# A change to a kernel

A Trainium2 kernel in raw Bass. Each change is traced through the code before it is run; then its result is given, and at the end why.

## The inputs

From the reference program:

~~~python
D_MODEL = 1024
BATCH = 1
SEQ = 256
DEPTH = 2
EPS = 1e-6
HEAD_DIM = 64
ROPE_THETA = 10000.0
BLOCK = 128
SWA_HEADS = 8
SWA_KV_HEADS = 2
SWA_WINDOW = BLOCK
DSA_HEADS = 8
DSA_KV_HEADS = 2
IDX_HEADS = 4
IDX_DIM = 64
DSA_TOPK = 256
RET_HEADS = 4
RET_KEY_DIM = 64
RET_VAL_DIM = 128
RET_CHUNK = 128
POOL_WINDOWS = (2, 4, 8, 16)
POOL_GROUP_DIM = 128
N_BRANCH = 4
BRANCH_WIDTH = 512
MEM_LEN = 256
X_HEADS = 4
X_HEAD_DIM = D_MODEL // X_HEADS
D_FF = (7 * D_MODEL) // 2
N_EXPERTS = 8
TOP_K = 2
IN_SIZES = (
    SWA_HEADS * HEAD_DIM, SWA_KV_HEADS * HEAD_DIM, SWA_KV_HEADS * HEAD_DIM,
    DSA_HEADS * HEAD_DIM, DSA_KV_HEADS * HEAD_DIM, DSA_KV_HEADS * HEAD_DIM,
    IDX_HEADS * IDX_DIM, IDX_DIM, IDX_HEADS,
    RET_HEADS * RET_KEY_DIM, RET_HEADS * RET_KEY_DIM, RET_HEADS * RET_VAL_DIM, RET_HEADS * RET_VAL_DIM,
    len(POOL_WINDOWS) * POOL_GROUP_DIM,
    N_BRANCH * D_MODEL,
)
D_IN = sum(IN_SIZES)
kernel_name = "hybrid_gated_parallel_mixer_block"
def setup_inputs(seed: int = 0) -> dict:
    key = jax.random.key(seed)
    ks = jax.random.split(key, 24)
    f32 = jnp.float32
    n_dense = (DEPTH + 1) // 2
    n_moe = DEPTH // 2
    n_pool = len(POOL_WINDOWS)
    xw = X_HEADS * X_HEAD_DIM
    def dense(k, shape, fan_in):
        return jax.random.normal(k, shape, f32) * (fan_in ** -0.5)
    def gain(k, shape, scale=0.02):
        return 1.0 + scale * jax.random.normal(k, shape, f32)
    return {
        "x": jax.random.normal(ks[0], (BATCH, SEQ, D_MODEL), f32),
        "mem": jax.random.normal(ks[1], (BATCH, MEM_LEN, D_MODEL), f32),
        "positions": jnp.arange(SEQ, dtype=jnp.int32)[None, :]
        + jax.random.randint(ks[2], (BATCH, 1), 0, 1024, dtype=jnp.int32),
        "norm_mix": gain(ks[3], (DEPTH, D_MODEL)),
        "w_in": dense(ks[4], (DEPTH, D_MODEL, D_IN), D_MODEL),
        "attn_sink": 0.5 * jax.random.normal(ks[5], (DEPTH, SWA_HEADS), f32),
        "w_branch": dense(ks[6], (DEPTH, N_BRANCH, BRANCH_WIDTH, D_MODEL), BRANCH_WIDTH),
        "w_out": dense(ks[7], (DEPTH, D_MODEL, D_MODEL), D_MODEL),
        "pool_w": dense(ks[8], (DEPTH, n_pool, POOL_GROUP_DIM, POOL_GROUP_DIM), POOL_GROUP_DIM),
        "pool_scale": gain(ks[9], (DEPTH, n_pool * POOL_GROUP_DIM), 0.1),
        "norm_cross": gain(ks[10], (DEPTH, D_MODEL)),
        "norm_mem": gain(ks[11], (DEPTH, D_MODEL)),
        "w_xq": dense(ks[12], (DEPTH, D_MODEL, xw), D_MODEL),
        "w_xkv": dense(ks[13], (DEPTH, D_MODEL, 2 * xw), D_MODEL),
        "w_xo": dense(ks[14], (DEPTH, xw, D_MODEL), xw),
        "norm_ffn": gain(ks[15], (DEPTH, D_MODEL)),
        "dense_w_gu": dense(ks[16], (n_dense, D_MODEL, 2 * D_FF), D_MODEL),
        "dense_w_down": dense(ks[17], (n_dense, D_FF, D_MODEL), D_FF),
        "router_w": dense(ks[18], (n_moe, D_MODEL, N_EXPERTS), D_MODEL),
        "moe_w_gu": dense(ks[19], (n_moe, N_EXPERTS, D_MODEL, 2 * D_FF), D_MODEL),
        "moe_w_down": dense(ks[20], (n_moe, N_EXPERTS, D_FF, D_MODEL), D_FF),
        "norm_final": gain(ks[21], (D_MODEL,)),
    }
def setup_inputs(seed=0):
    import zlib
    import numpy as np
    out = dict(_drawn_inputs(seed))
    spreads = {}
    factors = {'attn_sink': 4.372, 'norm_cross': 2.667, 'norm_final': 2.747}
    for name, (base, spread) in spreads.items():
        noise = np.random.default_rng([zlib.crc32(name.encode()), seed]).standard_normal(out[name].shape)
        drawn = base * np.exp(spread * noise) if base else spread * noise
        out[name] = __import__('jax').numpy.asarray(drawn.astype(out[name].dtype))
    for name, factor in factors.items():
        out[name] = (out[name] * factor).astype(out[name].dtype)
    return out
~~~

## The kernel

This version passes the check below. Parts that the changes do not touch are left out, as marked.

~~~python
import math
from contextlib import ExitStack
import numpy as np
import concourse.bass as bass
from concourse import mybir
F32 = mybir.dt.float32
F32R = mybir.dt.float32r
I32 = mybir.dt.int32
U32 = mybir.dt.uint32
ALU = mybir.AluOpType
ACT = mybir.ActivationFunctionType
AX = mybir.AxisListType
P = 128
EPS = 1e-6
# ... lines 15 to 30 left out
CAP = 96
GROUP = 32
GROUPS_X = CAP // GROUP
STRIPS = P // GROUP
ROUTE_IDS = 6
# ... lines 36 to 41 stand in the diff
CYCLE = 6
LEAD = 5
RING = 36864
UNIT = 512
# ... lines 46 to 50 left out
class Chunk:
    def __init__(self, name, ktiles, n, parity):
        self.name, self.ktiles, self.n, self.parity = name, ktiles, n, parity
        self.blocks = ktiles // 4
        self.numbers = [None] * self.blocks
def plan_chunks():
# ... lines 57 to 59 left out
        for half in range(2):
# ... lines 61 to 67 left out
    for c in chunks:
# ... lines 69 to 71 left out
        elif c.name not in ("idx", "xo1"):
            order += [(c, i) for i in range(c.blocks)]
# ... lines 74 to 81 left out
class Signal:
    def __init__(self, sem, steps):
        self.sem, self.steps = sem, list(steps)
    def at(self, turn, step):
        return turn * len(self.steps) + (self.steps.index(step) + 1)
# ... lines 87 to 92 left out
    pieces, freed_by, before, at = [], [], [], 0
# ... lines 94 to 96 left out
        for o, step in enumerate(job):
# ... lines 98 to 128 left out
def build(nc, x_in, mem_in, positions, norm_mix, w_in, attn_sink, w_branch, w_out, pool_w, pool_scale,
          norm_cross, norm_mem, w_xq, w_xkv, w_xo, norm_ffn, dense_w_gu, dense_w_down, router_w,
          moe_w_gu, moe_w_down, norm_final, out):
    DEPTH, D = norm_mix.shape
    T = x_in.shape[1]
    NT = T // P
    KD = D // P
    E, F = moe_w_down.shape[1], moe_w_down.shape[2]
    UNITS = F // UNIT
    JOBS_MAX = E + ROUTE_IDS
    assert NT == 2 and KD == 8 and UNITS == 7 and E == 8 and DEPTH == 2
# ... lines 140 to 142 left out
    JOB = plan_job()
    PIECES, FREED_BY = plan_ring(JOB, E)
    SPARE_PIECES, SPARE_FREED_BY = plan_spare(JOB)
# ... lines 146 to 155 left out
    with ctx:
        def sb(name, shape, dt=F32):
            return ctx.enter_context(nc.sbuf_tensor(name, shape, dt))
# ... lines 159 to 162 left out
        def sem(name):
            return ctx.enter_context(nc.semaphore(name))
        x = sb("x", [P, NT, D])
        tok, tok_low = sb_shared("tok", [P, NT, D], "tok_low", [P, NT * D])
# ... lines 167 to 185 left out
        ident = sb("ident", [P, P])
# ... lines 187 to 197 left out
        rw = sb("rw", [P, KD, 8])
        pos_i = sb("pos_i", [P, NT], I32)
        pos_f = sb("pos_f", [P, NT])
# ... lines 201 to 206 stand in the diff
        rs_ffn = sb("rs_ffn", [P, NT])
        rs_mem = sb("rs_mem", [P, NT])
        rs_scores = rs_mem
# ... lines 210 to 234 left out
        q_tok = view(area_b, 0, NT, D)
        k_tok = view(area_a, 0, NT, D)
        v_tok = o_buf[:, :, :, :].rearrange("p a t n -> p (a t n)").rearrange("p (t n) -> p t n", t=NT)
        decayed = tok[:, :, :].rearrange("p t d -> p (t d)")[:, 0:1536].rearrange("p (h n) -> p h n", h=4)
        xs_scores = view(area_a, 0, NT, 4, T)
        turned_sums = view(area_a, 0, 2, 2, T)
        mem_junk = view(heads_t[:, :, :].rearrange("p a t -> p (a t)"), 0, NT, D)
        kT_hi, qT_hi = view(heads_low, 0, 8, T), view(heads_low, 8 * T, 8, T)
        kT_lo, qT_lo = view(tok_low, 0, 8, T), view(rvg_low, 0, 8, T)
        v_hi = view(o_low, 0, NT, D)
# ... lines 245 to 247 left out
        merged = tok
# ... lines 249 to 257 left out
        quartered = tok[:, :, :].rearrange("p t (b q i) -> p t q b i", b=KD, q=STRIPS)
# ... lines 259 to 261 left out
        final_gain = got
# ... lines 263 to 265 left out
        gained = flat_heads[:, 0:1024]
# ... lines 267 to 272 left out
        hidden0_t = view(memT[:, :, :].rearrange("p k n -> p (k n)"), 0, GROUPS_X, slab(0) // GROUP, GROUP)
        hidden1_t = view(rvg[:, :, :, :].rearrange("p a t n -> p (a t n)"), 0, GROUPS_X, slab(1) // GROUP, GROUP)
# ... lines 275 to 277 left out
        route_i = sb("route_i", [P, E + ROUTE_IDS + 1], I32)
        N_MORE = E + ROUTE_IDS
# ... lines 280 to 288 left out
        bank = [ctx.enter_context(nc.psum_tensor(f"bank{i}", [P, 512], F32)) for i in range(8)]
        gate_banks, up_banks = (bank[0:2], bank[2:4], bank[4:6]), (bank[6:8], bank[0:2], bank[2:4])
        down_banks, row_banks, pick_bank = bank[4:6], bank[6:8], bank[0]
        first_gather = [bank[4][:, 0:256], bank[5][:, 0:256], bank[6][:, 0:256], bank[7][:, 256:512]]
        logits, earlier_members = bank[7][:, 0:16], bank[7][:, 64:66]
        placed, members_of = bank[7][:, 80:96], bank[7][:, 96:112]
        def acc(c, t):
            return bank[2 * c.parity + t]
        def small(layer, name):
            return bank[4 + small_bank[layer][name]]
# ... lines 299 to 316 left out
        expert_landed = [sem(f"expert_landed{i}") for i in range(len(JOB))]
# ... lines 318 to 320 left out
        small_full = Signal(sem("small_full"), [f"{l} {s}" for l in range(DEPTH) for s in SMALL[l]])
        bank_free = [Signal(sem(f"bank_free{b}"), [f"{l} {s}" for l in range(DEPTH) for s in SMALL[l] if small_bank[l][s] == b])
                     for b in range(4)]
        acc_free = [Signal(sem(f"acc_free{q}"), [c.name for c in CHUNKS if c.parity == q and c.name not in ("bq", "aq", "rqk")]) for q in range(2)]
# ... lines 325 to 329 left out
        setup_free = sem("setup_free")
        norm_names = ["mix", "cross", "ffn"]
        norm_act = Signal(sem("norm_act"), [f"{n} {s}" for n in norm_names for s in ("sq", "root")])
        norm_dve = Signal(sem("norm_dve"), [f"{n} {s}" for n in norm_names for s in ("sq", "inv")])
# ... lines 334 to 341 stand in the diff
                                        "tB0", "tB1", "mem 0", "mem 2", "mem 4", "mem 6", "m0", "m1", "m2", "m3"]
                        + [f"c{i}" for i in range(4)]
                        + ["xp00", "xp10", "xt0", "xt1", "xp01", "xp11", "xt2", "xt3"] + [f"f{i}" for i in range(4)])
        values_hi = Signal(sem("values_hi"), ["xkv2", "xkv3"])
        mem_split = Signal(sem("mem_split"), ["0", "2", "4", "6"])
        mem_scaled = sem("mem_scaled")
        turned_hi = Signal(sem("turned_hi"), TURNED)
        turned_lo = Signal(sem("turned_lo"), TURNED)
        mem_turned = Signal(sem("mem_turned"), ["w0", "w1", "w2", "w3"])
        ROPE_CHUNKS = ["idx", "bq", "kv", "aq", "rqk"]
        rope_mult = Signal(sem("rope_mult"), [f"{c}{t}" for c in ROPE_CHUNKS for t in range(NT)])
        rope_add = Signal(sem("rope_add"), [f"{c}{t}" for c in ROPE_CHUNKS for t in range(NT)])
        weigh = Signal(sem("weigh"), [f"{t} head{h}" for t in range(NT) for h in range(4)])
        rank = Signal(sem("rank"), [f"{t} {s}" for t in range(NT) for s in
# ... lines 356 to 358 left out
        soft_dve = {g: Signal(sem(f"soft_dve_{g}"), ["max", "sunk", "shift", "sink shift", "total", "inv"]
                              if g[0] == "a" else ["max", "shift", "inv"]) for g in GROUPS}
        soft_normed = sem("soft_normed")
        branch_split = Signal(sem("branch_split"), ["A", "B"])
        soft_act = {g: Signal(sem(f"soft_act_{g}"), ["exp"] + (["sink exp"] if g[0] == "a" else [])) for g in GROUPS}
        ret_act = Signal(sem("ret_act"), ["squares", "root"])
        ret_dve = Signal(sem("ret_dve"), ["inv"])
        up_added = Signal(sem("up_added"), [f"{b}{h}" for b in "CAB" for h in range(2)])
        xsoft_dve = Signal(sem("xsoft_dve"), [f"{s}{i}" for i in range(2) for s in ("max", "shift0", "shift", "inv", "normed")])
        dense_tr = Signal(sem("dense_tr"), ["tr"])
        dense_silu = Signal(sem("dense_silu"), ["silu"])
        dense_hid = Signal(sem("dense_hid"), ["hid"])
        dense_hi = Signal(sem("dense_hi"), ["hi"])
        dense_lo = Signal(sem("dense_lo"), ["lo"])
        dense_acc = Signal(sem("dense_acc"), ["half0", "half1"])
        units = [str(v) for v in range(XUNITS)]
        ffn_silu = Signal(sem("ffn_silu"), [str(g) for g in range(GROUPS_X)])
        ffn_hid = Signal(sem("ffn_hid"), units)
        ffn_tr = Signal(sem("ffn_tr"), units)
# ... lines 378 to 388 left out
        pick_copied = sem("pick_copied")
        tables_ready = sem("tables_ready")
        x_gathered = sem("x_gathered")
        first_gathered_full = sem("first_gathered_full")
# ... lines 393 to 399 stand in the diff
        groups_full = sem("groups_full")
        groups_copied = sem("groups_copied")
        first_rows = sem("first_rows")
        route_dve = sem("route_dve")
# ... lines 404 to 413 left out
        def expert_pieces(j, o):
            return PIECES[j][o] if isinstance(j, int) and j < E else SPARE_PIECES[o]
        def by_row(j, o):
            return isinstance(j, int) and j == E - 1 and o >= len(JOB) - BY_ROW
        def row_landed(o, n):
            return final_row_landed[len(JOB) - 1 - o][n]
# ... lines 420 to 424 left out
        def expert_in(j, o):
            if isinstance(j, int) and j < E:
                return 16 * sum(transfers(i, o) for i in range(j + 1))
            return j * 16 + 16 * (sum(transfers(i, o) for i in range(E)) - (E - 1))
# ... lines 429 to 437 left out
        def expert_done(j, o):
            return j * len(JOB) + o + 1
        def rows_of(strip):
            return slice(strip * GROUP, (strip + 1) * GROUP)
# ... lines 442 to 456 left out
        def chunk_source(name, i, layer):
            rows = slice(i * 512, (i + 1) * 512)
# ... lines 459 to 526 left out
        def _(sp):
# ... lines 528 to 532 left out
            def load_expert(e, o, j):
                if not isinstance(j, int):
                    if SPARE_FREED_BY[o] is None:
                        sp.wait_ge(expert_used, expert_done(j - 1, len(JOB) - 1))
# ... lines 537 to 546 left out
                if by_row(j, o):
                    for n in range(ROWS):
                        to = ring_at(j, o, n * D)
                        sp.dma_start(ring[:, to:to + D], expert_source(e, o)[:, n * D:(n + 1) * D]).then_inc(row_landed(o, n), 16)
# ... lines 551 to 613 left out
            n_more = sp.value_load(route_i[0:1, N_MORE:N_MORE + 1], min_val=0, max_val=ROUTE_IDS)
# ... lines 615 to 619 left out
            sp.wait_ge(x_scaled, n_more + (E - 1))
            sp.nop()
            sp.dma_start(final_gain, norm_final.rearrange("(a d) -> a d", a=1).broadcast_to([P, D])).then_inc(final_landed, 16)
            for half in range(2):
                cols = slice(half * 512, (half + 1) * 512)
                sp.wait_ge(final_rows, 1 + half)
                sp.dma_start(out[0, 0:P, cols], tok[:, 0, cols]).then_inc(stored, 16)
            sp.wait_ge(last_rows, 1)
            sp.dma_start(out[0, P:T, 0:512], tok[:, 1, 0:512]).then_inc(stored, 16)
# ... lines 629 to 731 left out
        def _(act):
# ... lines 733 to 748 left out
            def square_sum(src, junk, own, turn, step):
                act.activation(junk[:, 0, :], src[:, 0, :], ACT.Square, accum_out=ss[:, 0:1]).then_inc(own.sem, 1)
                act.wait_ge(own.sem, own.at(turn, step))
            def root_of_mean(own, other, turn, step):
                act.wait_ge(other.sem, other.at(turn, step))
                act.activation(rt[:, :], ss[:, :], ACT.Sqrt, bias=eps_sb[:, 0:1], scale=1.0 / D).then_inc(own.sem, 1)
# ... lines 755 to 757 left out
            def split_gain(layer, name, dst, kind, q):
                act.wait_ge(small_full.sem, full_at(layer, name))
                for i, k in enumerate((2 * q, 2 * q + 1)):
                    ins = act.activation(dst[:, 0, k, :], small(layer, name)[:, i * T:(i + 1) * T], ACT.Copy,
                                         scale=gain_at(layer, kind, k))
                ins.then_inc(act_hi.sem, 1)
            def split_pool(layer, i):
                act.wait_ge(small_full.sem, full_at(layer, f"pooly{i}"))
                for j in range(2):
                    g = 2 * i + j
                    ins = act.activation(stat1[:, 0, g, :], small(layer, f"pooly{i}")[:, j * T:(j + 1) * T], ACT.Copy,
                                         scale=gains[:, 64 + 4 * layer + g:65 + 4 * layer + g])
# ... lines 770 to 792 left out
            def evac(layer, c, dst, rs, func=ACT.Copy):
                act.wait_ge(block_used, chunk_at(layer, c.name))
                act.activation(dst[:, 0], acc(c, 0)[:, :], func, scale=rs[:, 0:1])
                act.activation(dst[:, 1], acc(c, 1)[:, :], func, scale=rs[:, 1:2]).then_inc(acc_free[c.parity].sem, 1)
            def exps(layer, g):
# ... lines 798 to 800 left out
                for h in range(8):
                    ins = act.activation(scores[:, h, 0:nk], scores[:, h, 0:nk], ACT.Exp, bias=snm[:, h:h + 1],
                                         scale=0.125, accum_out=ssum[:, h:h + 1])
# ... lines 804 to 807 left out
            def relu(layer, name, lo, nk):
                act.wait_ge(small_full.sem, full_at(layer, name))
                (act.activation(relu_sb[:, lo:4:2, 0:nk],
                                       small(layer, name)[:, 0:2 * nk].rearrange("p (h n) -> p h n", h=2), ACT.Relu,
                                       scale=0.125)).then_inc(bank_sem(layer, name), 1)
# ... lines 813 to 829 left out
            def retention_sums(layer):
                for t in range(NT):
                    act.wait_ge(small_full.sem, full_at(layer, f"ro{t}"))
                    for h in range(4):
                        ins = act.activation(o_buf[:, 0, t, h * P:(h + 1) * P], small(layer, f"ro{t}")[:, h * P:(h + 1) * P], ACT.Square,
                                             accum_out=rss[:, t, h:h + 1])
                ins.then_inc(ret_act.sem, 1)
                act.wait_ge(ret_act.sem, ret_act.at(layer, "squares"))
                act.activation(rrt[:, :, :], rss[:, :, :], ACT.Sqrt, bias=eps_sb[:, 0:1], scale=1.0 / P).then_inc(ret_act.sem, 1)
            def cross_exps(layer, i):
                act.wait_ge(xsoft_dve.sem, xsoft_dve.at(layer, f"shift{i}"))
                for t in range(NT):
# ... lines 842 to 845 left out
                    ins.then_inc(bank_sem(layer, f"xs{t}{i}"), 1)
# ... lines 847 to 863 left out
            def first_layer_extras(name, i):
                if (name, i) == ("kv", 0):
# ... lines 866 to 870 left out
                    for h in range(4):
                        lg = float(np.log1p(-np.float32(2.0 ** (-5.0 - h))))
                        act.activation(decay[:, h, :], sel_mask[:, 0:T].bitcast(I32), ACT.Exp, scale=lg).then_inc(trig_step, 1)
                elif (name, i) == ("pu", 1):
                    act.wait_ge(trig_dve, TRIG_REDUCED)
                    act.activation(sin1[:, :, :], red, ACT.Sin).then_inc(trig_step, 1)
                    act.activation(nsin1[:, :, :], red, ACT.Sin, scale=-1.0).then_inc(trig_step, 1)
# ... lines 878 to 886 left out
            def work(layer, name, i):
# ... lines 888 to 1005 left out
                elif at == ("xo1", 1):
# ... lines 1007 to 1009 left out
                    else:
# ... lines 1011 to 1015 left out
                        act.activation(part_logits[:, :], bank[0][:, 0:T], ACT.Copy).then_inc(groups_copied, 1)
                        root_of_mean(norm_act, norm_dve, layer, "ffn sq")
            def router_rows(name, q):
                act.wait_ge(small_full.sem, full_at(1, name))
                for i, k in enumerate((2 * q, 2 * q + 1)):
                    ins = act.activation(feed_t[:, k, :], small(1, name)[:, i * T:(i + 1) * T], ACT.Copy,
                                         scale=gain_at(1, "ffn", k))
# ... lines 1023 to 1050 left out
            def expert_silu(j, first):
                act.wait_ge(expert_used, expert_done(j, U0 - 1))
                if not first:
                    act.wait_ge(ffn_tr.sem, ffn_tr.at(j - 1, "1"))
# ... lines 1055 to 1066 left out
            def expert_job(j, first, last=False):
                expert_silu(j, first)
                if last:
                    act.activation(rrt[:, 0, 0:1], eps_sb[:, :], ACT.Sqrt)
                act.wait_ge(rows_full, j + 1)
                if not last:
                    act.activation(got[:, 0:512], row_banks[0][:, :], ACT.Copy)
                    act.activation(got[:, 512:768], row_banks[1][:, 0:256], ACT.Copy).then_inc(rows_copied, 1)
                act.wait_ge(pick_turned, j + 1)
                act.activation(turned_pick, pick_bank[:, :].rearrange("p (b t) -> p b t", b=2), ACT.Copy).then_inc(pick_copied, 1)
                act.wait_ge(expert_used, expert_done(j, len(JOB) - 1))
                act.activation(y_sb[:, 0, :], down_banks[0][:, :], ACT.Copy).then_inc(y_copied_act, 1)
# ... lines 1079 to 1088 left out
            act.activation(rrt[:, 0, 0:1], eps_sb[:, :], ACT.Copy)
# ... lines 1090 to 1118 left out
            act.activation(tok[:, 0, :], x[:, 0, :], ACT.Copy, scale=rs_ffn[:, 0:1])
            act.activation(tok[:, 1, :], x[:, 1, :], ACT.Copy, scale=rs_ffn[:, 1:2]).then_inc(tokens_act, 1)
# ... lines 1121 to 1123 left out
            act.activation(rt_exp, rt_diff, ACT.Exp).then_inc(route_act, 1)
            expert_job(0, True)
            act.wait_ge(routed, 1)
            n_jobs = act.value_load(route_i[0:1, N_MORE:N_MORE + 1], min_val=0, max_val=ROUTE_IDS) + E
# ... lines 1128 to 1144 stand in the diff
        @block.vector
        def _(dve):
            def lo(b, width=UNIT):
                dve.wait_ge(hi_done, number(b) + 1)
# ... lines 1149 to 1155 left out
            def square_sum(src, junk, own):
                dve.scalar_tensor_tensor(out=junk[:, 1, :], in0=src[:, 1, :], scalar=1.0, in1=src[:, 1, :],
                                                op0=ALU.mult, op1=ALU.mult, accum_out=ss[:, 1:2]).then_inc(own.sem, 1)
# ... lines 1159 to 1161 left out
            def scale_of_sums(rs, own, other, turn, pre):
                dve.wait_ge(other.sem, other.at(turn, f"{pre}root"))
                dve.reciprocal(rs[:, :], rt[:, :]).then_inc(own.sem, 1)
# ... lines 1165 to 1205 left out
            def split_rows(layer, name, k0, t):
                dve.wait_ge(act_hi.sem, act_hi.at(layer, name))
                cols = slice(t * P, (t + 1) * P)
                (dve.tensor_tensor(stat1[:, 1, k0:k0 + 4, cols],
                                          small(layer, name)[:, :].rearrange("p (k n) -> p k n", k=4),
                                          f32_of(stat1[:, 0, k0:k0 + 4, cols]), ALU.subtract)).then_inc(bank_sem(layer, name), 1)
            def split_branch(layer, letter, k0):
                for t in range(NT):
                    cols = slice(t * P, (t + 1) * P)
# ... lines 1215 to 1232 left out
            def rotate(layer, name):
# ... lines 1234 to 1238 left out
                for t in range(NT):
                    if n:
                        dve.wait_ge(rope_add.sem, rope_add.at(layer, f"{ROPE_CHUNKS[n - 1]}{t}"))
                    src, scale = acc(c, t), rs_mix[:, t:t + 1]
# ... lines 1243 to 1297 left out
            def soft_start(layer, g):
                t, sig = int(g[1]), soft_dve[g]
                nk, banks = P * (t + 1), 2 * (t + 1)
# ... lines 1301 to 1333 left out
            def soft_end(layer, g):
# ... lines 1335 to 1341 left out
                dve.reciprocal(sinv[:, :], ssum[:, :]).then_inc(sig.sem, 1)
# ... lines 1343 to 1361 left out
            def retention_normed(layer):
                dve.wait_ge(ret_act.sem, ret_act.at(layer, "root"))
                dve.reciprocal(rrs[:, :, :], rrt[:, :, :]).then_inc(ret_dve.sem, 1)
                dve.wait_ge(ret_dve.sem, ret_dve.at(layer, "inv"))
                dve.wait_ge(acc_free[CH["rg"].parity].sem, acc_free[CH["rg"].parity].at(layer, "rg"))
                for t in range(NT):
                    for h in range(4):
                        cols = slice(h * P, (h + 1) * P)
# ... lines 1370 to 1373 left out
            def gated(layer, name, between=None):
                branch, half, c = name[2], int(name[3]), CH[name]
                cols = slice(half * 512, (half + 1) * 512)
# ... lines 1377 to 1385 left out
                if branch != "D":
                    dve.tensor_tensor(merged[:, :, cols], merged[:, :, cols], gate[:, :, :], ALU.add).then_inc(up_added.sem, 1)
            def residual(layer, name):
# ... lines 1389 to 1391 left out
                for t in range(NT):
# ... lines 1393 to 1396 left out
                    xs = x[:, t, half * 512:(half + 1) * 512]
# ... lines 1398 to 1403 left out
            def cross_start(layer, i):
                for t in range(NT):
                    dve.wait_ge(small_full.sem, full_at(layer, f"xs{t}{i}"))
# ... lines 1407 to 1410 left out
                for t in range(NT):
                    cols = slice(4 * t + 2 * i, 4 * t + 2 * i + 2)
                    dve.tensor_scalar(snm[:, cols], smx[:, cols], rs_scores[:, t:t + 1], -1.0, ALU.mult, ALU.mult
                                      ).then_inc(xsoft_dve.sem, 1)
            def cross_inv(layer, i):
                dve.wait_ge(bank_sem(layer, f"xs1{i}"), emptied_at(layer, f"xs1{i}"))
                dve.reciprocal(of_heads(sinv, i), of_heads(ssum, i)).then_inc(xsoft_dve.sem, 1)
# ... lines 1418 to 1449 left out
            def work_of(layer, name, i):
# ... lines 1451 to 1459 left out
                elif at == ("bq", 0):
                    if layer == 0:
                        dve.wait_ge(mem_landed, 16)
                        scale_of_rows(tok, mem_junk, rs_mem, mem_dve, mem_act, 0, "")
                        for t in range(NT):
                            dve.tensor_scalar(tok[:, t, :], tok[:, t, :], rs_mem[:, t:t + 1], None, ALU.mult).then_inc(mem_scaled, 1)
# ... lines 1466 to 1581 left out
                elif at == ("xo0", 1):
                    residual(layer, "xo0")
                    if layer:
                        dve.wait_ge(acc_free[CH["xo0"].parity].sem, acc_free[CH["xo0"].parity].at(layer, "xo0"))
                        dve.tensor_reduce(group_sum, ident[:, :].rearrange("p (g e) -> p e g", g=4)[:, 0:8, :], AX.X, ALU.add)
                        dve.memset(bank[0][:, 0:T], 0.0).then_inc(groups_zeroed, 1)
# ... lines 1588 to 1604 left out
            def hidden_split(u, first):
                dve.wait_ge(dense_hi.sem, dense_hi.at(u, "hi"))
                for t in range(NT):
                    cols = slice(t * P, (t + 1) * P)
# ... lines 1609 to 1611 left out
            def dense_work(which, u, i):
# ... lines 1613 to 1628 left out
                if which == "d":
# ... lines 1630 to 1635 left out
                    for t in range(NT):
                        xs = x[:, t, i * 512:(i + 1) * 512]
                        ins = dve.tensor_tensor(xs, xs, bank[4 + 2 * i + t][:, :], ALU.add)
                    ins.then_inc(dense_acc.sem, 1)
            def expert_hidden(j, v, first):
                if v == 0:
                    dve.wait_ge(ffn_silu.sem, ffn_silu.at(j, str(GROUPS_X - 1)))
                    dve.wait_ge(up_halved, j + 1)
                    if not first:
                        dve.wait_ge(ffn_tr.sem, ffn_tr.at(j - 1, "1"))
                else:
                    dve.wait_ge(expert_used, expert_done(j, D0 - 1))
                for g in range(GROUPS_X):
# ... lines 1649 to 1653 left out
            def expert_turned(j, v):
                dve.wait_ge(ffn_hid.sem, ffn_hid.at(j, str(v)))
                for g in range(GROUPS_X):
                    ins = dve.transpose((hidden0_t, hidden1_t)[v][:, g, :, :].rearrange("p m n -> p (m n)"),
                                        x_silu[g][:, v * UNIT:v * UNIT + slab(v)])
                ins.then_inc(ffn_tr.sem, 1)
            def gathered(j):
                dve.wait_ge(rows_copied, j)
                ins = dve.transpose(turned_rows.rearrange("p g k n -> p (g k n)"), got[:, 0:GROUPS_X * 256])
                ins.then_inc(x_gathered, 1)
                dve.wait_ge(x_gathered, j + 1)
                dve.tensor_tensor(x_t, turned_rows, gain_at(1, "ffn", 0, KD).rearrange("p (g k n) -> p g k n", g=1, n=1).broadcast_to(
                    [P, GROUPS_X, KD, GROUP]), ALU.mult).then_inc(x_scaled, 1)
            def first_gathered(q):
                dve.wait_ge(first_gathered_full, q + 1)
                for i, k in enumerate((2 * q, 2 * q + 1)):
                    got_k = first_gather[q][:, i * CAP:(i + 1) * CAP].rearrange("p (g n) -> p g n", g=GROUPS_X)
# ... lines 1671 to 1681 left out
            def scattered(j):
                for i in range(2 * NT):
                    t, half = i // 2, i % 2
                    xs = x[:, t, half * 512:(half + 1) * 512]
                    dve.wait_ge(scatter_full, j * (2 * NT) + (i + 1))
                    dve.tensor_tensor(xs, xs, row_banks[half][:, :], ALU.add).then_inc(scatter_added, 1)
            def expert_job(j, first, last=False):
                if not first:
                    scattered(j - 1)
                picks(j)
                expert_hidden(j, 0, first)
                expert_turned(j, 0)
                expert_hidden(j, 1, first)
                expert_turned(j, 1)
                if not last:
# ... lines 1697 to 1706 stand in the diff
                return rt_area[:, at:at + NT * n].rearrange("p (t e) -> p t e", t=NT)
            top, idx, idx_f = of_tokens(16), of_tokens(32), of_tokens(48)
            first_member, first_place, first_slot = (rt_area[:, a:a + NT] for a in (0, 2, 4))
            member, places, junk = of_tokens(96), of_tokens(144), of_tokens(160)
# ... lines 1711 to 1714 left out
            order_of, numbers = ids[:, 0:E], slots_iota[:, 0:E]
# ... lines 1716 to 1757 left out
            def route_weights():
# ... lines 1759 to 1761 left out
                step(dve.reciprocal(w1, w1))
                step(dve.tensor_tensor(w2, w1, rt_exp, ALU.mult))
            def route_order():
                step(dve.tensor_scalar(keys, numbers, -1.0, float(E - 1), ALU.mult, ALU.add))
# ... lines 1766 to 1834 left out
            dve.tensor_copy(gains[:, 0:16], bank[0][:, 0:16]).then_inc(setup_free, 1)
# ... lines 1836 to 1848 left out
            scale_of_sums(rs_mix, norm_dve, norm_act, 0, "mix ")
# ... lines 1850 to 1870 left out
            dve.sem_inc(x_gathered, 1)
            expert_job(0, True)
            dve.wait_ge(routed, 1)
            n_jobs = dve.value_load(route_i[0:1, N_MORE:N_MORE + 1], min_val=0, max_val=ROUTE_IDS) + E
# ... lines 1875 to 1896 stand in the diff
                x_hi, x_lo = stationary[:, 0, k, cols], stationary[:, 1, k, cols]
                wh, wl = w_hi[:, slot(b), kt, 0:n], low[:, kt, 0:n]
                pe.matmul(dst, x_hi, wh, start=start, stop=False)
                pe.matmul(dst, x_hi, wl, start=False, stop=False)
                return pe.matmul(dst, x_lo, wh, start=False, stop=stop)
            def consume(b, stationary, k0, dsts, n, first, last, low=in_place_lo, between=None, signal_rows=False):
# ... lines 1903 to 1905 left out
                for t, dst in enumerate(dsts):
                    if t and between is not None:
                        between()
                    for kt in range(4):
                        if opening and t == 0:
                            opening_piece(kt)
                        ins = product(dst[:, 0:n], stationary, k0 + kt, slice(t * P, (t + 1) * P), b, low(b), kt, n,
                                      first and kt == 0, last and kt == 3)
# ... lines 1914 to 1933 left out
            def transposes(layer, name, tiles):
                b = opened(layer, name)
                for i, src in enumerate(tiles):
                    ins = pe.transpose(b[:, i * P:(i + 1) * P], src, ident[:, :])
# ... lines 1938 to 1940 left out
            def scores_of(layer, g):
                t, q0, kt_ = int(g[1]), (5 if g[0] == "a" else 0), (4 if g[0] == "a" else 9)
                nk, banks = P * (t + 1), 2 * (t + 1)
                hn = 8 // banks
                for i in range(0, banks, 2):
                    pair = [opened(layer, f"s_{g}_{i + r}") for r in range(2)]
                    for j in range(hn):
                        for r, b in enumerate(pair):
                            h = first_head(g, i + r) + j
                            rows = slice(r * 64, r * 64 + 64)
# ... lines 1951 to 1961 left out
            def outs_of(layer, g):
# ... lines 1963 to 1966 left out
                for k in range(t + 1):
                    for r in range(2):
                        rows = slice(r * 64, r * 64 + 64)
                        first = r * 4 * (t + 1) + k
# ... lines 1971 to 1990 left out
            def pooled(layer):
# ... lines 1992 to 1994 left out
                for i in range(2):
                    b = opened(layer, f"pool{i}")
                    for j in range(2):
                        g, at = 2 * i + j, j * T
                        cols = slice(g * P, (g + 1) * P)
# ... lines 2000 to 2025 left out
            def retention_outs(layer):
                released(layer, "rv")
                for t in range(NT):
                    b = opened(layer, f"ro{t}")
                    for h in range(4):
                        if t == 0:
                            emptied(layer, f"st{h}")
                        cols = slice(h * P, (h + 1) * P)
# ... lines 2034 to 2074 left out
            def last_feed_rows():
                names = ["f2", "f3"]
                banks = [opened(1, name) for name in names]
# ... lines 2078 to 2101 left out
            def after(layer, name, i):
# ... lines 2103 to 2105 left out
                elif at == ("idx", 0) and layer == 0:
                    pe.wait_ge(more_landed, 4 * 16)
                    b = opened(0, "gains")
                    pe.transpose(b[:, 0:56], more_rows, ident[0:56, 0:56]).then_inc(small_full.sem, 1)
# ... lines 2110 to 2181 left out
                    cross_outs(layer, 1)
                elif at == ("xo1", 1) and layer:
                    router_products(0)
                    last_feed_rows()
# ... lines 2186 to 2192 stand in the diff
                              start=True, stop=True)
            def router_products(half):
                if half == 0:
                    pe.wait_ge(inputs_landed, 2 * 16)
# ... lines 2197 to 2200 left out
                for g in range(4):
                    ins = pe.matmul(bank[0][32 * g:32 * g + 8, 0:T], rw[:, 4 * half + g, :], feed_t[:, 4 * half + g, :],
# ... lines 2203 to 2228 left out
            def turned_products(layer, c, b, moving):
                pe.wait_ge(lo_done, number(b) + (1 + SLOTS))
                wh, wl = turned_view(w_hi, b), turned_view(low_in_place, b)
                for k0 in (0, 4):
# ... lines 2233 to 2236 left out
                    for j in range(2):
                        cols = slice(j * P, (j + 1) * P)
                        whole, high = acc(c, j)[:, :].rearrange("p (a n) -> p a n", a=2), acc(c, j)[:, 0:T]
                        steps = [(part, k) for part in ((0, 1) if k0 == 0 else (1, 0)) for k in range(k0, k0 + 4)]
                        for part, k in steps:
                            if part:
                                ins = pe.matmul(high, wl[:, k, cols], moving[:, 0, k, :], start=False, stop=False)
                            else:
                                ins = pe.matmul(whole, wh[:, k, cols], moving[:, 0:2, k, :], start=(k == 0), stop=(k == KD - 1))
# ... lines 2246 to 2295 left out
            def up_products(j, o, g, v):
# ... lines 2297 to 2299 left out
                while b < hi:
# ... lines 2301 to 2303 left out
                    cols = slice((b - 4 * v) * P, (b - 4 * v + n) * P)
# ... lines 2305 to 2332 left out
            def down_products(j, o, groups):
                v, m0 = (0, (o - D0) * ROWS) if o < D1 else (1, (o - D1) * ROWS)
                hidden = (hidden0_t, hidden1_t)[v]
                opens, ends = o == D0, o == len(JOB) - 1
                for n in range(ROWS):
                    if by_row(j, o):
                        pe.wait_ge(row_landed(o, n), 16)
                    for h in range(2):
                        for a in range(2):
                            at = ring_at(j, o, n * D + h * 512)
                            ins = pe.matmul(down_banks[0][rows_of(2 * h + a), :], hidden[:, a, m0 + n, :], ring[:, at:at + 512],
                                            start=(opens and n == 0), stop=(ends and n == ROWS - 1))
                    if groups < GROUPS_X or n % 2 == 0:
                        continue
                    for a in range(2):
                        for h in range(2):
                            at = ring_at(j, o, (n - 1 + a) * D + h * 512)
                            ins = pe.matmul(down_banks[1][rows_of(2 * h + a), :], hidden[:, 2, m0 + n - 1 + a, :], ring[:, at:at + 512],
                                            start=(opens and n == 1), stop=(ends and n == ROWS - 1))
                ins.then_inc(expert_used, 1)
            def expert_ready(j, o, first):
                if o == G0 and not first:
                    pe.wait_ge(x_scaled, j)
                    pe.wait_ge(pick_copied, j)
                elif first and o < U0 and o % 2 == 0:
                    q = o // 2
                    pe.wait_ge(first_x_dve if q % 2 else first_x_act, q // 2 + 1)
                elif first and o == U0:
                    pe.wait_ge(route_dve, ROUTE_COUNTED)
                elif o == U0:
                    pe.wait_ge(scatter_added, j * (2 * NT))
                elif o == D0:
                    pe.wait_ge(ffn_tr.sem, ffn_tr.at(j, "0"))
                    if not first:
                        pe.wait_ge(y_copied_act, j)
                        pe.wait_ge(y_copied_dve, j)
                elif o == D1:
                    pe.wait_ge(ffn_tr.sem, ffn_tr.at(j, "1"))
                if not by_row(j, o):
                    pe.wait_ge(expert_landed[o], expert_in(j, o))
            def gather(q):
                for i, kt in enumerate((2 * q, 2 * q + 1)):
                    for t in range(NT):
                        ins = pe.matmul(first_gather[q][:, i * CAP:(i + 1) * CAP], tok[:, t, kt * P:(kt + 1) * P],
                                        pick[:, t, :], start=(t == 0), stop=(t == NT - 1))
                ins.then_inc(first_gathered_full, 1)
            def rows_of_next(j, groups):
                pe.wait_ge(picks_made, j + 1)
                pe.wait_ge(ffn_hid.sem, ffn_hid.at(j, "1"))
                for g in range(groups):
# ... lines 2383 to 2386 left out
                ins.then_inc(rows_full, 1)
                for b in range(2):
                    for t in range(NT):
# ... lines 2390 to 2401 stand in the diff
                pe.wait_ge(y_copied_act, j + 1)
                pe.wait_ge(y_copied_dve, j + 1)
                pe.wait_ge(pick_copied, j + 1)
# ... lines 2405 to 2413 stand in the diff
                        continue
                    expert_ready(j, o, first)
                    if o < D0:
                        up_block(j, o, groups, first)
                    else:
                        down_products(j, o, groups)
                    if o in SCATTER_AT and not first:
                        t = SCATTER_AT.index(o)
                        if t == 0:
                            outputs_ready(j - 1)
                        else:
                            pe.wait_ge(scatter_added, j * (2 * NT) - 2)
                        scatter(t, row_banks, scatter_full, groups_before)
                    if o == PICKS_AT:
                        rows_of_next(j, groups_next)
# ... lines 2429 to 2431 left out
            pe.transpose(bank[0][:, 0:16], gain_rows, ident[0:16, 0:16]).then_inc(setup_full, 1)
# ... lines 2433 to 2439 left out
                if layer == 0:
                    for step in DENSE:
                        dense_unit_block(*step)
            first_member, member = rt_area[:, 0:NT], rt_area[:, 96:112]
# ... lines 2444 to 2450 stand in the diff
                gather(q)
                if q == 2:
                    pe.wait_ge(route_dve, ROUTE_MEMBER)
                    pe.matmul(placed, triu, member, start=True, stop=True)
                    pe.matmul(members_of, ones, member, start=True, stop=True).then_inc(route_full, 1)
            groups_of = [GROUPS_X - (JOB_ORDER[j] >= E - LIGHT) for j in range(E)] + [GROUPS_X]
            for j in range(E - 1):
# ... lines 2458 to 2469 stand in the diff
        "moe_w_gu", "moe_w_down", "norm_final"]
def kernel(**inputs):
    import numpy as _np
# ... lines 2473 to 2485 left out
~~~

## The check

Each version is built for the chip and then run in the instruction-level simulator with its race detector on. The run must end, and the outputs must be finite and agree with the reference within bounds. A version can fail by a data race, a semaphore race, a deadlock, NaN or inf, wrong values, a read of memory that it has not written, or a refusal by the build. The simulator fills memory that was never written with NaN and refuses most reads of bytes that still belong to an earlier tile. The race detector takes semaphore waits and drains, with what follows from them, as order. Queue order serves between TensorE's matmuls and transposes, except in the row-tile case below; on another engine it does not order a compute instruction's write after an earlier compute instruction's read, whatever the distance. It also counts as data races, when nothing orders them, two engines on one PSUM bank and 32-partition quadrant, reads included; two matmuls from different row tiles of one tiling mode into one bank and quadrant; and two Pool instructions in which different Q7 cores both read or both write the same 16 partitions, the cores being counted from each operand's start partition. A wait on an engine's compute instruction covers its earlier compute instructions. Most reads of SBUF or PSUM bytes last written under another tensor's name are refused, padding included.

## Change 1, to the kernel above

~~~diff
--- before.py
+++ after.py
@@ -36,6 +36,7 @@
 LIGHT = 4
 JOB_ORDER = (0, 4, 1, 5, 2, 6, 3, 7)
 SCATTER_AT = (1, 3)
+BRANCH_AT = 18
 FIRST_KEY = 8192.0
 TURNED = [f"x{w}{n}" for w in "kq" for n in range(4)]
 SLOTS = 6
@@ -201,6 +202,8 @@
         eps_sb = sb("eps_sb", [P, 1])
         ones, triu, slots_iota = (pool_m1[:, i, :] for i in range(3))
         ss = sb("ss", [P, NT])
+        halves_ss = sb("halves_ss", [P, NT, 2])
+        rest_ss = sb("rest_ss", [P, NT])
         rt = sb("rt", [P, NT])
         rs_mix = sb("rs_mix", [P, NT])
         rs_cross = sb("rs_cross", [P, NT])
@@ -334,8 +337,8 @@
         mem_act = Signal(sem("mem_act"), ["sq", "root"])
         mem_dve = Signal(sem("mem_dve"), ["sq", "inv"])
         tokens_act = sem("tokens_act")
-        ends_act = Signal(sem("ends_act"), ["sq0", "root0", "sq1", "root1"])
-        ends_dve = Signal(sem("ends_dve"), ["gained", "inv0", "inv1"])
+        ends_act = Signal(sem("ends_act"), ["sq00", "sq01", "root0", "sq10", "sq11", "root1"])
+        ends_dve = Signal(sem("ends_dve"), ["rest0", "gained0", "inv0", "gained1", "rest1", "inv1"])
         final_rows = sem("final_rows")
         last_rows = sem("last_rows")
         act_hi = Signal(sem("act_hi"), [f"h{i}" for i in range(4)] + ["pooly0", "pooly1", "tC0", "tC1", "tA0", "tA1",
@@ -393,7 +396,6 @@
         scatter_full = sem("scatter_full")
         scatter_added = sem("scatter_added")
         last_full = sem("last_full")
-        last_added = sem("last_added")
         route_full = sem("route_full")
         rows_added = sem("rows_added")
         groups_zeroed = sem("groups_zeroed")
@@ -1128,17 +1130,24 @@
             with act.Fori(1, n_jobs - 1) as j:
                 expert_job(j, False)
             expert_job(n_jobs - 1, False, True)
-            act.wait_ge(last_added, 2)
-            act.activation(tok[:, 0, :], x[:, 0, :], ACT.Square, accum_out=ss[:, 0:1]).then_inc(ends_act.sem, 1)
-            act.wait_ge(ends_act.sem, ends_act.at(0, "sq0"))
-            act.activation(rt[:, 0:1], ss[:, 0:1], ACT.Sqrt, bias=eps_sb[:, 0:1], scale=1.0 / D).then_inc(ends_act.sem, 1)
-            act.wait_ge(last_added, 4)
-            act.activation(tok[:, 1, :], x[:, 1, :], ACT.Square, accum_out=ss[:, 1:2]).then_inc(ends_act.sem, 1)
-            act.wait_ge(ends_act.sem, ends_act.at(0, "sq1"))
-            act.activation(rt[:, 1:2], ss[:, 1:2], ACT.Sqrt, bias=eps_sb[:, 0:1], scale=1.0 / D).then_inc(ends_act.sem, 1)
-            act.wait_ge(ends_dve.sem, ends_dve.at(0, "inv1"))
+            def ending(t, half):
+                act.wait_ge(last_full, 2 * t + half + 1)
+                act.activation(tok[:, t, half * 512:(half + 1) * 512], bank[2 * t + half][:, :], ACT.Square,
+                               accum_out=halves_ss[:, t, half:half + 1]).then_inc(ends_act.sem, 1)
+            def ending_root(t, step):
+                act.wait_ge(ends_act.sem, ends_act.at(0, step))
+                act.wait_ge(ends_dve.sem, ends_dve.at(0, f"rest{t}"))
+                act.activation(rt[:, t:t + 1], halves_ss[:, t, 1:2], ACT.Sqrt, bias=rest_ss[:, t:t + 1], scale=1.0 / D).then_inc(ends_act.sem, 1)
+            ending(0, 0)
+            ending(0, 1)
+            ending_root(0, "sq01")
+            ending(1, 0)
+            ending(1, 1)
+            ending_root(1, "sq11")
             for half in range(2):
                 cols = slice(half * 512, (half + 1) * 512)
+                if half == 0:
+                    act.wait_ge(ends_dve.sem, ends_dve.at(0, "inv1"))
                 act.activation(tok[:, 1, cols], gained[:, cols], ACT.Copy, scale=rs_mix[:, 1:2]).then_inc(last_rows, 1)
             act.wait_ge(last_rows, 2)
             act.dma_start(out[0, P:T, 512:1024], tok[:, 1, 512:1024]).then_inc(stored, 16)
@@ -1697,10 +1706,6 @@
                     gathered(j + 1)
                 dve.wait_ge(expert_used, expert_done(j, len(JOB) - 1))
                 dve.tensor_copy(y_sb[:, 1, :], down_banks[1][:, :]).then_inc(y_copied_dve, 1)
-            def last_scattered(t, half):
-                dve.wait_ge(last_full, 2 * t + half + 1)
-                xs = x[:, t, half * 512:(half + 1) * 512]
-                dve.tensor_tensor(xs, xs, bank[2 * t + half][:, :], ALU.add).then_inc(last_added, 1)
             def step(ins):
                 link(ins, route_dve)
             def of_tokens(at, n=8):
@@ -1875,22 +1880,31 @@
             with dve.Fori(1, n_jobs - 1) as j:
                 expert_job(j, False)
             expert_job(n_jobs - 1, False, True)
-            for t in range(NT):
-                for half in range(2):
-                    last_scattered(t, half)
-            dve.wait_ge(last_added, 4)
+            def rest_of(t):
+                dve.tensor_scalar(rest_ss[:, t:t + 1], halves_ss[:, t, 0:1], 1.0 / D, EPS, ALU.mult, ALU.add).then_inc(ends_dve.sem, 1)
+            def inverse_root(t):
+                dve.wait_ge(ends_act.sem, ends_act.at(0, f"root{t}"))
+                dve.reciprocal(rs_mix[:, t:t + 1], rt[:, t:t + 1]).then_inc(ends_dve.sem, 1)
+            def gained_half(half):
+                cols = slice(half * 512, (half + 1) * 512)
+                dve.wait_ge(last_full, 3 + half)
+                dve.tensor_tensor(gained[:, cols], bank[2 + half][:, :], final_gain[:, cols], ALU.mult).then_inc(ends_dve.sem, 1)
+            def scaled_half(half):
+                cols = slice(half * 512, (half + 1) * 512)
+                dve.scalar_tensor_tensor(out=tok[:, 0, cols], in0=bank[half][:, :], scalar=rs_mix[:, 0:1], in1=final_gain[:, cols],
+                                         op0=ALU.mult, op1=ALU.mult).then_inc(final_rows, 1)
             dve.wait_ge(final_landed, 16)
-            dve.tensor_tensor(gained, x[:, 1, :], final_gain, ALU.mult).then_inc(ends_dve.sem, 1)
-            dve.wait_ge(ends_act.sem, ends_act.at(0, "root0"))
-            dve.reciprocal(rs_mix[:, 0:1], rt[:, 0:1]).then_inc(ends_dve.sem, 1)
+            dve.wait_ge(ends_act.sem, ends_act.at(0, "sq00"))
+            rest_of(0)
+            gained_half(0)
+            inverse_root(0)
+            gained_half(1)
+            dve.wait_ge(ends_act.sem, ends_act.at(0, "sq10"))
+            rest_of(1)
             dve.wait_ge(ends_dve.sem, ends_dve.at(0, "inv0"))
-            for half in range(2):
-                cols = slice(half * 512, (half + 1) * 512)
-                if half:
-                    dve.wait_ge(ends_act.sem, ends_act.at(0, "root1"))
-                    dve.reciprocal(rs_mix[:, 1:2], rt[:, 1:2]).then_inc(ends_dve.sem, 1)
-                dve.scalar_tensor_tensor(out=tok[:, 0, cols], in0=x[:, 0, cols], scalar=rs_mix[:, 0:1], in1=final_gain[:, cols],
-                                         op0=ALU.mult, op1=ALU.mult).then_inc(final_rows, 1)
+            scaled_half(0)
+            inverse_root(1)
+            scaled_half(1)
         @block.tensor
         def _(pe):
             def product(dst, stationary, k, cols, b, low, kt, n, start, stop):
@@ -2186,7 +2200,7 @@
                     keep_clock(3)
                     router_products(1)
                     router_logits()
-                    keep_clock(9)
+                    keep_clock(4)
             def keep_clock(n, into=2):
                 for k in range(n):
                     pe.matmul(bank[into][:, :].rearrange("p (k n) -> p k n", k=2), rvg_low[:, 0:P], rvg_low[:, 0:UNIT].rearrange("p (k n) -> p k n", k=2),
@@ -2390,12 +2404,12 @@
                         at = (2 * b + t) * P
                         ins = pe.transpose(pick_bank[:, at:at + P], gate_pick[:, t, b * P:(b + 1) * P], ident[:, :])
                 ins.then_inc(pick_turned, 1)
-            def scatter(t, banks, full, groups):
+            def scatter(t, banks, full, groups, opens=True):
                 for b in range(groups - 1):
                     for h in range(2):
                         rows = slice(64 * h, 64 * h + 64)
                         ins = pe.matmul(banks[h][:, :], turned_pick[rows, b, t * P:(t + 1) * P], y_sb[rows, b, :],
-                                        start=(b == 0), stop=(b == groups - 2))
+                                        start=(opens and b == 0), stop=(b == groups - 2))
                         if b == groups - 2:
                             ins.then_inc(full, 1)
             def outputs_ready(j):
@@ -2405,9 +2419,21 @@
             def scatter_last(j, groups):
                 outputs_ready(j)
                 for t in range(NT):
-                    scatter(t, bank[2 * t:2 * t + 2], last_full, groups)
-            def expert_job(j, first, groups=GROUPS_X, groups_before=GROUPS_X, groups_next=GROUPS_X):
-                for o in range(len(JOB)):
+                    scatter(t, bank[2 * t:2 * t + 2], last_full, groups, opens=False)
+            def tokens_first(t):
+                for half in range(2):
+                    pe.matmul(bank[2 * t + half][:, :], ident[:, :], x[:, t, half * 512:(half + 1) * 512], start=True, stop=False)
+            def last_blocks(groups, tokens):
+                for o in range(BRANCH_AT, len(JOB)):
+                    if tokens and o == BRANCH_AT:
+                        pe.wait_ge(ffn_tr.sem, ffn_tr.at(E - 1, "1"))
+                        pe.wait_ge(pick_copied, E)
+                    if tokens and o < BRANCH_AT + NT:
+                        tokens_first(o - BRANCH_AT)
+                    expert_ready(E - 1, o, False)
+                    down_products(E - 1, o, groups)
+            def expert_job(j, first, groups=GROUPS_X, groups_before=GROUPS_X, groups_next=GROUPS_X, blocks=len(JOB)):
+                for o in range(blocks):
                     if o == D0 - UP_TAIL:
                         up_blocks_by_half(j, groups)
                     if D0 - UP_TAIL <= o < D0:
@@ -2444,7 +2470,7 @@
             pe.wait_ge(route_dve, ROUTE_FIRST)
             pe.matmul(earlier_members, triu, first_member, start=True, stop=False)
             pe.matmul(earlier_members[:, 1:NT], ones, first_member[:, 0:1], start=False, stop=True).then_inc(route_full, 1)
-            keep_clock(2, 0)
+            keep_clock(4, 0)
             pe.wait_ge(tokens_act, 1)
             pe.wait_ge(pick_ready, 1)
             for q in range(4):
@@ -2458,12 +2484,17 @@
                 expert_job(j, j == 0, groups_of[j], groups_of[j - 1], groups_of[j + 1])
             pe.wait_ge(routed, 1)
             n_more = pe.value_load(route_i[0:1, N_MORE:N_MORE + 1], min_val=0, max_val=ROUTE_IDS)
-            expert_job(E - 1, False, groups_of[E - 1], groups_of[E - 2], GROUPS_X)
+            expert_job(E - 1, False, groups_of[E - 1], groups_of[E - 2], GROUPS_X, blocks=BRANCH_AT)
             with pe.If(n_more < 1):
+                last_blocks(groups_of[E - 1], True)
                 scatter_last(E - 1, groups_of[E - 1])
             with pe.If(n_more > 0):
+                last_blocks(groups_of[E - 1], False)
                 with pe.Fori(0, n_more) as k:
                     expert_job(k + E, False)
+                pe.wait_ge(pick_copied, n_more + E)
+                for t in range(NT):
+                    tokens_first(t)
                 scatter_last(n_more + (E - 1), GROUPS_X)
 _INS = ["x", "mem", "positions", "norm_mix", "w_in", "attn_sink", "w_branch", "w_out", "pool_w", "pool_scale",
         "norm_cross", "norm_mem", "w_xq", "w_xkv", "w_xo", "norm_ffn", "dense_w_gu", "dense_w_down", "router_w",
~~~

### Trace

1. The hunks in order.
   - `BRANCH_AT = 18` is a new constant.
   - `halves_ss` [P,2,2] and `rest_ss` [P,2] are new SBUF tensors, 24 bytes per partition together.
   - `ends_act` and `ends_dve` get new step lists, and `last_added` goes.
   - ACT squares banks 0 to 3 directly (`ending`, `ending_root`). DVE drops `last_scattered` and gains `rest_of`, `inverse_root`, `gained_half`, `scaled_half`.
   - `keep_clock` goes 9 to 4 and 2 to 4.
   - `scatter` gets `opens`. `tokens_first` places x in banks 0 to 3, and `last_blocks` runs blocks from 18 on inside the two branches.

2. Arithmetic of the ending. Bank `2*t+half` gets `ident.T @ x[:, t, half]` with `start=True, stop=False`, then `scatter(..., opens=False)` adds onto it. The sum equals the old x plus the expert output. `rest_ss` is halves0/D + EPS, and the root is sqrt(halves1/D + rest), so the mean square plus EPS is complete. The values agree with the old form, and x itself has no reader left after this. Nothing wrong numerically.

3. Does PE read x before the earlier scatters have been added? In job 7, `expert_ready` at `o == U0` waits `scatter_added` for 7*4 = 28. DVE's `scattered(6)` brings the count to 28. U0 precedes block 18 if 18 is at D0 or later, which the use of `down_products` in `last_blocks` presupposes. In the other branch, the last Fori job has j = n_more+7 and waits 4*j in the same way. Closed by the U0 wait.

4. Are banks 0 to 3 free at `tokens_first`? The gate and up sets use banks 0 to 7, `pick_bank` is bank 0.
   - At block 18 PE waits `ffn_tr.at(7, "1")`, whose transposes come after `ffn_hid` "1", and those after the silu reads.
   - It also waits `pick_copied` for 8, which ACT raises after copying bank 0.
   - In the Fori branch, `pick_copied` for n_more+8 follows, and D1 of the last job has already waited for `ffn_tr` "1".
   
   Down products write banks 4 and 5 and do not overlap. `rows_of_next` must fall before block 18, since `last_blocks` never calls it; the value of `PICKS_AT` is left out.

5. Accumulation state. The Trainium skill's PSUM page says a first_mm matmul clears the bits of its bank and written quadrants and sets them again for its outputs. `tokens_first` covers 128 partitions and 512 columns with one such matmul per bank. Later matmuls without it add. The scatter uses rows 64*h for `banks[h]`, so each bank sees one row tile of the 64 mode, plus the full-height identity matmul. Banks 0 to 3 open only one group each, so no other group clears the bits in between.

6. `last_full` runs 1, 2, 3, 4 for banks 0, 1, 2, 3: in `scatter`, h=0 increments before h=1. `ending(t, half)` waits `2*t+half+1`, and `gained_half(half)` waits 3+half. Every reader waits for its bank's last matmul. PE against either reader is ordered.

7. ACT against DVE on one PSUM bank. First bank 0: ACT reads it in `ending(0, 0)`. DVE reads it in `scaled_half(0)`, after `inverse_root(0)` waited for root0. ACT's root0 waits for sq01, so both squares of t=0 are done. Bank 1 is covered by the same chain. These two banks close.

8. Bank 2: is DVE's read ordered with ACT's square?
   - DVE: waits sq00 (value 1), `rest_of(0)` raises `ends_dve` to 1, then `gained_half(0)` waits `last_full` 3 and reads `bank[2]`, raising `ends_dve` to 2.
   - ACT: sq00, sq01, then `ending_root(0, "sq01")` waits `ends_act` 2 and `ends_dve` rest0 = 1, then `ending(1, 0)` waits `last_full` 3 and reads `bank[2]`.
   
   ACT's only wait on DVE before sq10 is value 1, which is reached before gained0. DVE's only wait on ACT before gained0 is sq00 = 1. The wait for sq10 stands after both gained halves. Once PE raises `last_full` to 3, both engines may read bank 2 on all four quadrants together. Nothing orders them either way.

9. Bank 3 likewise. DVE's `gained_half(1)` follows `inverse_root(0)`, so it follows root0 (`ends_act` 3). ACT's `ending(1, 1)` reads `bank[3]` after `last_full` 4; its next wait on `ends_dve` is rest1 = 5, in `ending_root(1)`, which comes after that read. DVE reaches the sq10 wait only after gained1, and sq10 does not cover sq11. Unordered too.

10. The Trainium skill's PSUM page states that ScalarE and VectorE on the same bank and quadrant collide, reads against reads included. The check counts this pair as a data race. The old ending read each bank on DVE only and gave ACT the SBUF copy x, so the collision is new.

11. Remaining places.
   - Deadlock: ACT needs rest0, DVE gives it after sq00. DVE needs sq10, which ACT issues after root0. ACT root1 needs rest1, which needs sq10. No cycle.
   - tok: DVE's writes of t=0 follow root0, hence the junk writes. ACT's writes of t=1 follow its wait on sq11.
   - `gained` on ACT waits inv1 = 6, after gained0 and gained1. It now may be written at `last_full` 3 while the bank 3 matmul still reads `turned_pick` and `y_sb`; whether `gained` shares bytes with those is left out.
   - New tensors: `halves_ss` is written by accum_out before each read, and `rest_ss` by DVE before ACT's bias. One-column operands are legal.

12. Weighing: arithmetic, PE ordering, and semaphore values hold. The unordered ACT and DVE reads of banks 2 and 3 stand on every schedule by the waits printed. The forecast is a data race, met first at bank 2 between `ending(1, 0)` and `gained_half(0)`.

Verdict before the run: it fails with a data race (chance of passing: 6 in 100).

### Result

The version failed with a data race.

~~~text
PsumBankConflict: PSUM bank conflict (core 0): Activation READ(bank2) and the earlier DVE READ(bank2) both use PSUM bank 2, partitions 0-31, and nothing orders them: the earlier instruction is DVE instruction #1065 and engine Activation is only synchronized with DVE instructions through #1064.
Prior Instruction I-5204 : DVE TensorTensor wait:S[last_full]>=3 out=[dt.float32@heads_t_set:[[4352, 128], [1, 512]]] in=[dt.float32@bank2_set:[[512, 128], [1, 512]], dt.float32@gate_set:[[1024, 128], [1, 512]]] op=AluOpType.mult  update:S[ends_dve]++1
Current Instruction I-3279 : ACT Activation wait:S[last_full]>=3 out=[dt.float32@tok_set+1024:[[2048, 128], [1, 512]], dt.float32@halves_ss_set+2:[[4, 128], [1, 1]]] in=[dt.float32@bank2_set:[[512, 128], [1, 512]], 0, 1, 0] func=ActivationFunctionType.Square  update:S[ends_act]++1
~~~

## Trying a fix

Step 8 found this: I-5204 is `gained_half(0)`, DVE #1065, and I-3279 is `ending(1, 0)`, both released by `last_full` 3, with ACT synchronized only through #1064, `rest_of(0)`. Step 9's bank 3 pair needs the same cure: ACT must wait for gained0 and gained1.

~~~diff
--- before.py
+++ after.py
@@ -1133,4 +1133,6 @@
             def ending(t, half):
                 act.wait_ge(last_full, 2 * t + half + 1)
+                if t:
+                    act.wait_ge(ends_dve.sem, ends_dve.at(0, f"gained{half}"))
                 act.activation(tok[:, t, half * 512:(half + 1) * 512], bank[2 * t + half][:, :], ACT.Square,
                                accum_out=halves_ss[:, t, half:half + 1]).then_inc(ends_act.sem, 1)
~~~

ACT now reads bank 2 after `ends_dve` 2 and bank 3 after 4. Neither wait closes a cycle: gained0 needs sq00, gained1 follows inv0, which needs root0, and DVE waits for sq10 only afterwards. Banks 0 and 1 stay ordered through root0. The remaining risk is the early write of `gained` beside the bank 3 matmul, whose operands' placement is left out. Passing is likely. Chance of passing: 88 in 100.

The patched version passed the check.

The run confirms that the two waits order ACT's squares of banks 2 and 3 after DVE's multiplies, without a deadlock; the patched version was not run on a chip. The patch cures the fault and gives up the overlap of the two engines on each of these banks. No run tested the bank 3 wait alone. The printed lines show no other place to mend.

## Why change 1 failed

The deciding rule is in the check's text: two engines on one PSUM bank and quadrant need an order, reads included. Before the change `last_scattered` gave these banks to DVE alone, and ACT squared `x` in SBUF behind `last_added`.

On a chip, harm comes where the reads overlap. The PSUM page of the Trainium skill measured ScalarE-read with VectorE-read collisions, which raise an error and mostly return wrong data.

The trace in hindsight. The forecast was right. Step 8 decided it, and the message's coverage bears it out. Step 9's second pair recounts correctly; the patched version orders it with the wait for gained1, though no run reported that pair by itself. Steps 4 and 11 rested in part on left-out lines: the value of `PICKS_AT`, and whether `gained` shares bytes with `turned_pick` or `y_sb`. The patched version keeps both arrangements and passes, so the check has no objection to either.

To carry over. When a change makes a second engine read a PSUM bank directly instead of an SBUF copy, look for waits, direct or through other steps, that order the two readers wherever they use the same bank and 32-partition quadrant; a shared wait on the matmul that filled it orders neither against the other.
